# A change to a kernel

A Trainium2 kernel in Tile for eight cores. Each change is traced through the code before it is run; then its result is given, and at the end why.

## The inputs

From the reference program:

~~~python
D_MODEL = 1024
BATCH = 1
SEQ = 512
DEPTH = 2
N_HEADS = 8
Q_LORA = 256
KV_LORA = 128
QK_NOPE = 64
QK_ROPE = 32
QK_DIM = QK_NOPE + QK_ROPE
V_DIM = 64
ATTN_WIDTH = N_HEADS * V_DIM
ROPE_THETA = 10000.0
Q_BLOCK = 128
D_SSM = 512
GROUP_CH = 16
N_GROUPS = D_SSM // GROUP_CH
STATE = 64
DT_MIN = 0.001
DT_MAX = 0.1
D_FF = ((8 * D_MODEL + 3 * 256 - 1) // (3 * 256)) * 256
IN_COLS = Q_LORA + KV_LORA + QK_ROPE + D_SSM + 2 * D_MODEL
EPS = 1e-6
kernel_name = "mla_s5_gated_hybrid_encoder"
~~~

The reference program's inputs, by name, type and shape, before any split over the cores:

~~~text
x: bfloat16 [1, 512, 1024]
norm1_g: bfloat16 [2, 1024]
w_in: bfloat16 [2, 1024, 2976]
q_lat_g: bfloat16 [2, 256]
w_uq: bfloat16 [2, 256, 768]
kv_lat_g: bfloat16 [2, 128]
w_uk: bfloat16 [2, 128, 512]
w_uv: bfloat16 [2, 128, 512]
q_norm_g: bfloat16 [2, 96]
k_norm_g: bfloat16 [2, 96]
w_attn_up: bfloat16 [2, 512, 1024]
ssm_lam_re: bfloat16 [2, 2, 32, 64]
ssm_lam_im: bfloat16 [2, 2, 32, 64]
ssm_log_dt: bfloat16 [2, 2, 32]
ssm_b_re: bfloat16 [2, 2, 32, 64, 16]
ssm_b_im: bfloat16 [2, 2, 32, 64, 16]
ssm_c_re: bfloat16 [2, 2, 32, 16, 64]
ssm_c_im: bfloat16 [2, 2, 32, 16, 64]
ssm_d: bfloat16 [2, 512]
w_glu: bfloat16 [2, 512, 2048]
w_o: bfloat16 [2, 1024, 1024]
norm2_g: bfloat16 [2, 1024]
w_ffn_gate: bfloat16 [2, 1024, 2816]
w_ffn_up: bfloat16 [2, 1024, 2816]
w_ffn_down: bfloat16 [2, 2816, 1024]
~~~

## The kernel

This version passes the check below. Parts that the changes do not touch are left out, as marked.

~~~python
import math
from contextlib import ExitStack
import ml_dtypes
import numpy as np
import concourse.bass as bass
from concourse import mybir
ALU = mybir.AluOpType
AF = mybir.ActivationFunctionType
AX = mybir.AxisListType
BF = mybir.dt.bfloat16
F32 = mybir.dt.float32
FH = mybir.dt.float16
G8 = [list(range(8))]
A = ("core_a", "core_b", "hbm")
EPS = 1e-6
NL = 2
# ... lines 17 to 36 left out
def _consts():
# ... lines 38 to 54 left out
    ch = 8.0 * np.arange(64)
# ... lines 56 to 67 left out
def kernel(tc, ins, outs):
    nc = tc.nc
    V, S, T, D = nc.vector, nc.scalar, nc.tensor, nc.sync
# ... lines 71 to 82 left out
    P = InOrder()
# ... lines 84 to 89 left out
    with ExitStack() as es:
        cp = es.enter_context(tc.sbuf_pool(name="cp", bufs=1))
        wp = es.enter_context(tc.sbuf_pool(name="wp", bufs=1))
        sp = es.enter_context(tc.sbuf_pool(name="sp", bufs=1))
        wk = es.enter_context(tc.sbuf_pool(name="wk", bufs=1))
        ps = es.enter_context(tc.psum_pool(name="ps", bufs=3))
        def mm(nm):
            return ps.tile([128, 512], F32, name=nm, tag="mm", bufs=3)
        def sm(nm, shape=(128, 512), dt=F32):
            return ps.tile(list(shape), dt, name=nm, tag="sm", bufs=3)
        def bb(nm, shape=(128, 512), dt=F32):
            return ps.tile(list(shape), dt, name=nm, tag="bb", bufs=2)
# ... lines 102 to 115 left out
        xb = cp.tile([128, 512], BF, name="xb")
        for ch in range(2):
            D.dma_start(out=xb[ch * 64:ch * 64 + 64, :], in_=ins["x"][0][:, ch * 512:ch * 512 + 512])
        cf = cp.tile([128, cf_np.shape[1]], F32, name="cf")
        S.dma_start(out=cf[:], in_=cf_d[:])
        lamin = cp.tile([16, 2, 2, 64], BF, name="lamin")
        for z, nm in enumerate(("ssm_lam_re", "ssm_lam_im")):
            S.dma_start(out=lamin[:, z], in_=ins[nm][:, :, :, :].rearrange("l d g p -> (l d g) p").unsqueeze(1).to_broadcast([16, 2, 64]))
        ldt = cp.tile([128, 16], BF, name="ldt")
        P.dma_start(out=ldt[:], in_=ins["ssm_log_dt"][:, :, :].rearrange("l d g -> (l d g)").partition_broadcast(128))
        bst = wp.tile([16, 3, 1024], BF, name="bst", tag="wfd")
        for z, nm in enumerate(("ssm_b_re", "ssm_b_im", "ssm_b_re")):
# ... lines 128 to 141 left out
        qkg = cp.tile([128, NL, 2, 96], BF, name="qkg")
        ropet = cp.tile([128, 64], F32, name="ropet")
# ... lines 144 to 146 left out
        wlat, wug, wuq, wuk, wuv, wau, wgl, wo, wfu, wfd = ({} for _ in range(10))
        def wsl(l):
            return ins["w_in"][l].rearrange("(k p) c -> p k c", p=128)
        def load_lat(l, h):
            if h == 0:
                wlat[l] = wp.tile([128, 8, 416], BF, name=f"wlat{l}", tag="wlat")
            return [D.dma_start(out=wlat[l][:, h * 4:h * 4 + 4, :], in_=wsl(l)[:, h * 4:h * 4 + 4, 0:416])]
# ... lines 154 to 174 left out
        def load_o(l):
            t = wo[l] = wp.tile([128, 8, 1024], BF, name=f"wo{l}", tag="wo")
            wsrc = ins["w_o"][l].rearrange("(k p) c -> p k c", p=128)
            return [D.dma_start(out=t[:, h * 2:h * 2 + 2], in_=wsrc[:, h * 2:h * 2 + 2]) for h in range(4)]
# ... lines 179 to 191 left out
        def load_gx():
            for ch in range(2):
                D.dma_start(out=gx[ch * 64:ch * 64 + 64, :], in_=ins["norm1_g"][0:1, ch * 512:ch * 512 + 512].partition_broadcast(64))
# ... lines 195 to 197 left out
        def behind(dmas, mm_):
            for d in dmas:
                tc.add_manual_dep(d.ins, mm_.ins.name,
                                  mybir.DependencyInfo(mybir.DependencyClass.Sync, mybir.DependencyReason.DATA))
        load_gx()
        load_lat(0, 0)
        pid = D.partition_id()
        load_lat(0, 1)
# ... lines 206 to 210 left out
        for z, nm in ((0, "ssm_c_re"), (1, "ssm_c_im"), (2, "ssm_c_re")):
            D.dma_start(out=cin[:, :, z, :], in_=ins[nm][:, :, :, :, :].rearrange("l d g c p -> (g c) (l d) p"))
        D.dma_start(out=ropet[:], in_=rope_d[bass.ds(pid * 128, 128), :])
        D.dma_start(out=qkg[:, :, 0, :], in_=ins["q_norm_g"][:, :].partition_broadcast(128))
        D.dma_start(out=qkg[:, :, 1, :], in_=ins["k_norm_g"][:, :].partition_broadcast(128))
        D.dma_start(out=din[:], in_=ins["ssm_d"][:, :].rearrange("l (g c) -> (l g) c", c=16).unsqueeze(1).to_broadcast([8, 8, 16]))
        load_u(0)
        D.dma_start(out=cb[:], in_=cb_d[:])
        xr = xb
# ... lines 220 to 230 stand in the diff
        lam = cp.tile([128, 2, 16], F32, name="lam")
        dt = cp.tile([128, 16], F32, name="dt")
        are = cp.tile([128, 16], F32, name="are")
        tht = cp.tile([128, 16], F32, name="tht")
        dcol = cp.tile([128, 8], F32, name="dcol")
# ... lines 236 to 238 left out
        def tab_lam():
            plam = bb("plam", (128, 2, 16), BF)
# ... lines 241 to 253 left out
        def tab_small(l):
# ... lines 255 to 260 left out
            V.tensor_scalar(r9[:], t9[:], MAGIC, MAGIC, op0=ALU.add, op1=ALU.subtract)
# ... lines 262 to 281 left out
        def tab_rnd(l, E):
            turn, rnd = st["turn"], st["rnd"]
            E.tensor_scalar(rnd[:], turn[:], MAGIC, MAGIC, op0=ALU.add, op1=ALU.subtract)
            E.tensor_tensor(turn[:], turn[:], rnd[:], op=ALU.subtract)
        def tab_sin(l):
            turn, rnd = st["turn"], st["rnd"]
            sinR = st["sinR"] = cp.tile([128, 8, 64], FH, name=f"sinR{l}", tag="sinR")
            S.activation(rnd[:], turn[:], AF.Sin, scale=math.pi)
            S.activation(sinR[:], turn[:], AF.Sin, scale=s2pi)
            S.activation(rnd[:], rnd[:], AF.Square)
# ... lines 292 to 299 left out
        def tab_rot(l):
            cosR = st["cosR"] = cp.tile([128, 8, 64], FH, name=f"cosR{l}", tag="cosR")
            if l == 0:
                S.activation(cosR[:], st["rnd"][:], AF.Copy, scale=-2.0, bias=1.0)
            else:
                P.tensor_scalar(cosR[:], st["rnd"][:], -2.0, 1.0, op0=ALU.mult, op1=ALU.add)
# ... lines 306 to 313 left out
        def tab_b(l, E, mid=None):
# ... lines 315 to 337 left out
        def tab_bb(l):
# ... lines 339 to 349 left out
            V.tensor_tensor(bb1[:], bb1[:], tb[:], op=ALU.add)
# ... lines 351 to 353 left out
        def tab_in(z):
            if z == 0:
                st["pb"] = bb("pb", (128, 2, 16, 16), BF)
            pb = st["pb"]
            if z < 2:
                if z == 1:
                    pass
                for c in range(16):
                    T.transpose(pb[:, z, c, :], bst[:, z:z + 2, :].rearrange("a z f -> a (z f)")[:, c::16], ident[0:16, 0:16])
                return
            bxy = cp.tile([128, 2, 16, 16], BF, name="bxy")
            S.copy(bxy[:].rearrange("p z c a -> p (z c a)"), pb[:].rearrange("p z c a -> p (z c a)"))
            st["bx"], st["by"] = bxy[:, 0], bxy[:, 1]
        def tab_c0():
            pc = st["pc"] = bb("pc", (128, 2, 4, 64), BF)
            for ld in range(4):
                for z in range(2):
                    T.transpose(pc[:, z, ld, :], cin[:, ld, z:z + 2, :].rearrange(fl), ident[0:64, 0:64])
        def tab_c1(nms):
            pc = st["pc"]
            for nm, z, sc in (("c1", 0, sgn2), ("c2", 1, -1.0), ("c1s", 0, -1.0), ("c2s", 1, sgn)):
                if nm in nms:
                    t = st[nm] = cp.tile([128, 16, 16], BF, name=nm)
                    S.activation(t[:].rearrange(fl), pc[:, z].rearrange(fl), AF.Copy, scale=sc)
# ... lines 378 to 385 stand in the diff
            for g in range(4):
                if l == 0:
                    S.activation(dgc[:, g, :], ident, AF.Copy, scale=dcol[:, g:g + 1])
                else:
                    P.tensor_scalar_mul(dgc[:, l * 4 + g, :], ident, dcol[:, l * 4 + g:l * 4 + g + 1])
        def tab_wb(l, z, E, ds=range(2)):
            if z == 0 and ds[0] == 0:
                st["wb"] = cp.tile([128, 8, 8, 16], FH, name=f"wb{l}", tag="wb")
            if ds[0] == 0:
                st[f"wt{z}"] = cp.tile([128, 8, 8, 16], FH, name=f"wt{z}_{l}", tag=f"wt{z}")
            t = st[f"wt{z}"]
            pw_, bb_ = ((st["pr"], st["bb1"]), (st["pi"], st["bb2"]))[z]
            for d in ds:
                ks = slice(7, None, -1) if d == 0 else slice(8, 0, -1)
                E.tensor_tensor(t[:, d * 4:d * 4 + 4], pw_[:, d * 4:d * 4 + 4, ks].unsqueeze(3).to_broadcast(s4),
                                bb_[:, :, d * 4:d * 4 + 4].rearrange("p c a -> p a c").unsqueeze(2).to_broadcast(s4), op=ALU.mult)
        def tab_wsum(l, E):
# ... lines 403 to 418 stand in the diff
            c = st[GSP[nm][z]]
            GB[(l, nm, z)] = t
            r = []
            for ds in (slice(0, 4), slice(4, 8)) if E is P else (slice(0, 8),):
                sh = [128, ds.stop - ds.start, 9, 16]
                r.append(E.tensor_tensor(t[:, ds], (st["pr"], st["pi"])[z][:, ds].unsqueeze(3).to_broadcast(sh),
                                         c[:, l * 8 + ds.start:l * 8 + ds.stop].unsqueeze(2).to_broadcast(sh), op=ALU.mult))
            return r
        def tab_ga(l, nm, E):
            _, _, op, dst = GSP[nm]
            t = dst[l] = cp.tile(sh9, FH, name=f"g{nm}{l}", tag=f"g{nm}")
            E.tensor_tensor(t[:], st[f"g{nm}0"][:], st[f"g{nm}1"][:], op=op)
# ... lines 431 to 437 stand in the diff
                for ti in range(8):
                    bpf = bpad[:, g, (7 - ti) * 16:(7 - ti) * 16 + 128]
                    bpb = bpad[:, 4 + g, (7 - ti) * 16:(7 - ti) * 16 + 128]
                    T.matmul(pT[:, o + ti * 16:o + 128], lhsT=bpf, rhs=ga[:, g, 0:8 - ti, :].rearrange(fl), start=(ti == 0), stop=False)
                    if ti == 0:
                        T.matmul(pT[:, o:o + 128], lhsT=ident, rhs=dgc[:, l * 4 + g, :], start=False, stop=False)
                    T.matmul(pT[:, o:o + (ti + 1) * 16], lhsT=bpb, rhs=ga[:, 4 + g, 8 - ti:9, :].rearrange(fl), start=False, stop=(ti == 7))
        def tab_tg(l):
            tg = TG[l] = cp.tile([128, 4, 128], FH, name=f"tg{l}", tag="tg")
            S.copy(tg[:].rearrange(fl), st["pT"][:])
        def split(src, nm, tag, shape, eng=None):
            hi = wk.tile(shape, FH, name=f"{nm}hi", tag=f"{tag}hi")
            lo = wk.tile(shape, FH, name=f"{nm}lo", tag=f"{tag}lo")
            if eng is None:
                S.copy(hi[:], src)
# ... lines 453 to 457 left out
        def warm(n):
# ... lines 459 to 461 left out
            dm = mm(f"warm{nwarm[0]}")
            for _ in range(n):
                T.matmul(dm[:], lhsT=xb[:, 0:128], rhs=xb[:], start=True, stop=True)
        def spare(pt_, n):
            for _ in range(n):
                T.matmul(pt_[:, 256:512], lhsT=xb[:, 0:128], rhs=xb[:, 0:256], start=True, stop=True)
        def fill(w):
            w() if callable(w) else warm(w)
        def norm(xr, n, l, nm, prec, w=(0, 0)):
# ... lines 471 to 478 left out
            rs = wk.tile([128, 1], F32, name=f"rs{nm}", tag="rs")
# ... lines 480 to 488 left out
            allx = []
            def tr(z, src, h):
                hs = slice(h * 256, h * 256 + 256)
                ov = owns[z][:].rearrange("p k r -> p (k r)")
# ... lines 493 to 497 left out
            allx = [wk.tile([128, 8, 256], FH, name=f"allx{nm}{h}", tag=f"allx{h}") for h in range(2)]
            own_h = [tr(0, xh, h) for h in range(2)]
            with tc.collective(replica_groups=G8, shared_outs=[a_[:] for a_ in allx], sems=2, stream="x") as cc:
                incs = [cc.remote_dma_broadcast_einops(allx[h][:], own_h[h], remote_sem=cc.sems[h], repeat="R p f -> S p R f")
                        for h in range(2)]
                for h in range(2):
                    cc.wait_inc(cc.sems[h], incs[h], acquire=[allx[h][:]])
# ... lines 505 to 509 left out
        def bcast(out_, in_, pat, rearr=False, stream="s", own=None, **sizes):
            own = own if own is not None else out_
            with tc.collective(replica_groups=G8, shared_outs=[own], sems=1, stream=stream) as cc:
                (r,) = cc.sems
                kw = {"rearrange" if rearr else "repeat": pat}
                if sizes:
                    kw["sizes"] = sizes
                inc = cc.remote_dma_broadcast_einops(out_, in_, remote_sem=r, **kw)
                cc.wait_inc(r, inc, acquire=[own])
        class Deferred:
            def __init__(self, n, l, nm, rs, s_prev, base):
                self.n, self.l, self.nm = n, l, nm
                self.s = wk.tile([128, 1], F32, name=f"s{nm}", tag="dsc", bufs=2)
                if s_prev is None:
                    P.tensor_scalar_min(self.s[:], rs[:], 1.0)
                else:
                    P.tensor_scalar(self.s[:], rs[:], s_prev[:], 1.0, op0=ALU.mult, op1=ALU.min)
                self.es = wk.tile([128, 1], F32, name=f"es{nm}", tag="des", bufs=2)
                P.tensor_scalar(self.es[:], self.s[:], self.s[:], EPS, op0=ALU.mult, op1=ALU.mult)
                self.hs = wk.tile([128, 1], F32, name=f"hs{nm}", tag="dhs", bufs=2)
                P.tensor_scalar_mul(self.hs[:], self.s[:], 0.5)
                self.bs = base
            def base(self):
                self.x = wk.tile([128, 512], F32, name=f"xs{self.nm}", tag="xsc")
                S.activation(self.x[:], self.bs[:], AF.Copy, scale=self.s[:])
            def add(self, p0, p1, cs, src):
                V.scalar_tensor_tensor(self.x[p0:p1, cs], src, self.hs[p0:p1], self.x[p0:p1, cs], op0=ALU.mult, op1=ALU.add)
            def alloc(self):
                nm = self.nm
                self.own = wk.tile([128, 8, 64], FH, name=f"own{nm}", tag="own0")
                self.allx = [wk.tile([128, 8, 256], FH, name=f"allx{nm}{h}", tag=f"allx{h}") for h in range(2)]
            def half(self, h):
                ks = slice(h * 4, h * 4 + 4)
                pt = ps.tile([128, 4, 64], F32, name=f"pt{self.nm}{h}", tag="mm", bufs=3)
                for b in range(2):
# ... lines 545 to 558 stand in the diff
                scr = wk.tile([128, 256], BF, name=f"scr{self.nm}{h}", tag="tz")
                S.activation(scr[:], self.x[:, h * 256:h * 256 + 256], AF.Square, accum_out=self.ss[:, h:h + 1])
            def rms(self):
                nm = self.nm
                pss = sm(f"pss{nm}")
# ... lines 564 to 566 left out
                V.tensor_scalar(ms[:], pss[:, 0:1], 1.0 / 1024, self.es[:], op0=ALU.mult, op1=ALU.add)
                rs = self.rs = wk.tile([128, 1], F32, name=f"rs{nm}", tag="rs")
                P.tensor_tensor(rs[:], ms[:], mhalf[:, 0:1], op=ALU.pow)
                return m_
            def factor(self):
# ... lines 572 to 579 stand in the diff
                nm = self.nm
                self.c = wk.tile([128, 8, 64], F32, name=f"call{nm}", tag="call")
                bcast(self.c[:], self.row[:], "R p f -> S p R f", False, "c")
                self.cf = self.c[:].rearrange("p r f -> p (r f)")
            def column(self):
                self.col = wk.tile([128, 4], F32, name=f"ccol{self.nm}", tag="ccol")
                bcast(self.col[:], self.rs[0:64, :], "R (q i) f -> S (R i) (q f)", False, "cc", own=self.col[:], q=4, i=16)
        def xk(allx, kk):
            return allx[kk // 4][:].rearrange("p r (k f) -> p r k f", k=4)[:, :, kk % 4, :]
        KORD = [(b * 2 + ch, ch * 4 + b) for b in range(4) for ch in range(2)]
        W = {"n1": (6, 6), "n2": (7, 7), "lat1": 3, "wo": 9, "ffn": 12}
# ... lines 591 to 596 left out
        for l in range(NL):
            prec = l == 0
            if l == 0:
                owns, allx, low, rs1 = norm(xr, 0, l, f"a{l}", prec, (3, pre0))
            else:
                owns, allx = [nd.own], nd.allx
            pl = (mm if l else sm)(f"pl{l}")
            no = len(owns)
            def lat_mm(z, ks, first, last):
                own = owns[z]
                for i, (kx, kw) in enumerate(ks):
                    st_, sp_ = first and i == 0, last and i == len(ks) - 1
# ... lines 609 to 611 left out
            if l == 0:
# ... lines 613 to 620 left out
                nf = Deferred(1, 0, "f0", rs1, None, xr)
                nf.base()
                mlat = lat_mm(1, KL, False, True)
                tab_in(0)
                load_g2()
                load_gates(0)
            else:
# ... lines 628 to 636 stand in the diff
                for i, (kx, kw) in list(enumerate(KORD))[i0:i1]:
                    m_ = T.matmul(pu[0:64, :], lhsT=wug[l][:, kw, 0:64], rhs=xk(allx, kx), start=(i == 0), stop=(i == 7))
                return m_
            tgate, pgts = {}, {}
            def gate(z, i0=0, i1=8):
                if i0 == 0:
                    pgts[z] = (mm, sm)[z](f"pgt{l}{z}")
                for i, (kx, kw) in list(enumerate(KORD))[i0:i1]:
                    m_ = T.matmul(pgts[z][:], lhsT=wug[l][:, kw, 64 + z * 128:192 + z * 128], rhs=xk(allx, kx), start=(i == 0), stop=(i == 7))
                return m_
            def gate_t(z):
                t_ = tgate[z] = wk.tile([128, 512], FH, name=f"tg{l}{z}", tag=f"tgate{z}")
                if l == 0:
                    S.activation(t_[:], pgts[z][:], AF.Tanh, scale=0.5)
                else:
                    gs = wk.tile([128, 512], F32, name=f"gs{z}", tag="zs")
                    V.tensor_tensor(gs[:], pgts[z][:], nd.cf, op=ALU.mult)
                    S.activation(t_[:], gs[:], AF.Tanh, scale=0.5)
            def gate_u(z):
                t_ = tgate[z]
                V.tensor_scalar(t_[:], t_[:], 1.0, (1.0, 0.25)[z], op0=ALU.add, op1=ALU.mult)
            lscr = wk.tile([128, 256], BF, name=f"lscr{l}", tag="lscr")
            lss = wk.tile([128, 2], F32, name=f"lss{l}", tag="lss")
            krp = wk.tile([128, 32], F32, name=f"krp{l}", tag="krp")
            krs = wk.tile([128, 1], F32, name=f"krs{l}", tag="krs")
# ... lines 662 to 664 left out
            if l:
                rsx = wk.tile([128, 1], F32, name="rsx", tag="rsx")
                P.tensor_tensor(rsx[:], nd.rs[:], nd.rs[:], op=ALU.mult)
# ... lines 668 to 671 left out
            for rows, cols, n in ((slice(0, 64), slice(0, 256), 256), (slice(64, 128), slice(0, 128), 128)):
                if l == 0:
                    V.tensor_tensor(lat32[rows, 0:n], pl[rows, cols], glat[rows, l, 0:n], op=ALU.mult)
                else:
                    V.scalar_tensor_tensor(lat32[rows, 0:n], pl[rows, cols], nd.rs[rows], glat[rows, l, 0:n], op0=ALU.mult, op1=ALU.mult)
            for rows in (slice(0, 64), slice(64, 128)):
                V.tensor_copy(krr[rows], pl[64:128, 128:160])
# ... lines 679 to 686 stand in the diff
                else:
# ... lines 688 to 697 stand in the diff
                plt2 = ps.tile([128, 64], FH, name=f"plu{l}{z}", tag="mm", bufs=3)
                for k in range(2):
# ... lines 700 to 702 left out
                V.tensor_copy(latT[:, 2], plt2[:])
                V.tensor_copy(latT[:, 0:2], plt[:])
# ... lines 705 to 715 stand in the diff
            pv = sm(f"pv{l}")
            for hh in range(2):
# ... lines 718 to 727 left out
            qst = wk.tile([128, 8], F32, name=f"qst{l}", tag="qst")
            qrs = wk.tile([128, 8], F32, name=f"qrs{l}", tag="qrs")
# ... lines 730 to 749 stand in the diff
            V.reduce_sum(qst[:, 4:8], qscr[:, 384:640].rearrange("p (h d) -> p h d", h=4), axis=AX.X)
            V.tensor_scalar(qst[:, 4:8], qst[:, 4:8], krs[:], 1.0 / 96, op0=ALU.add, op1=ALU.mult)
            V.tensor_scalar_add(qst[:, 4:8], qst[:, 4:8], le[:, 1:2])
            P.tensor_tensor(qrs[:, 4:8], qst[:, 4:8], mhalf[:, 4:8], op=ALU.pow)
            V.reduce_sum(qst[:, 0:4], qscr[:, 0:384].rearrange("p (h d) -> p h d", h=4), axis=AX.X)
# ... lines 755 to 783 stand in the diff
                for g in range(4):
                    for tau in range(8):
                        T.matmul(pug[:, g * 64:g * 64 + 64], lhsT=eg[0:64, g, (7 - tau) * 16:(7 - tau) * 16 + 128],
                                 rhs=ut[:].rearrange("p (n t) -> p t n", t=8)[:, tau, :], start=(tau == 0), stop=(tau == 7))
# ... lines 788 to 790 left out
            V.tensor_tensor(k1[:], pk[:, 0:256].rearrange("p (h d) -> p h d", h=4),
                            qkg[:, l, 1, 0:64].unsqueeze(1).to_broadcast([128, 4, 64]), op=ALU.mult)
# ... lines 793 to 795 left out
            V.tensor_tensor(q1[:, :, 0:64], pqv[:, :, 0:64], qkg[:, l, 0, 0:64].unsqueeze(1).to_broadcast([128, 4, 64]), op=ALU.mult)
# ... lines 797 to 799 left out
            V.tensor_tensor(kf[:, :, 64:96], kr1[:].unsqueeze(1).to_broadcast([128, 4, 32]),
                            qrs[:, 4:8].unsqueeze(2).to_broadcast([128, 4, 32]), op=ALU.mult)
            kqp = {}
            def kq_split(nm):
                kqp[nm] = split(kqf[nm][:], f"{nm}f{l}", f"{nm}s", [128, 4, 96]) if prec else [kqf[nm]]
            def kq_send(nm):
                parts = kqp[nm]
                np_ = len(parts)
                ksend = wk.tile([96, 2, 4, np_, 64], FH, name=f"{nm}snd{l}", tag=f"{nm}snd")
                for y, qp in enumerate(parts):
                    pqk = sm(f"p{nm}{l}{y}", (128, 4, 2, 64), FH)
# ... lines 811 to 815 left out
                    else:
                        kqp[nm + "c"] = S.copy(dst, pqk[0:96])
                kt = wk.tile([96, np_, 8, 64], FH, name=f"{nm}t{l}", tag=f"{nm}t")
                bcast(kt[:], ksend[:].rearrange("p h j z f -> p (h j) z f"), "R p S z f -> S p z R f", True, f"{nm}t")
                return kt
            pug = ssm_shuffle()
# ... lines 822 to 836 stand in the diff
            V.tensor_tensor(q1[:, :, 64:96], q1[:, :, 64:96], qtmp[:], op=ALU.add)
# ... lines 838 to 850 stand in the diff
                    for l2 in range(NL):
# ... lines 852 to 859 stand in the diff
            for dg in range(8):
# ... lines 861 to 870 stand in the diff
            sR = st["sinR"][:].rearrange(fl)
# ... lines 872 to 877 left out
            def att_s(t):
                pS_ = pSs[t] = mm(f"pS_{l}{t}")
# ... lines 880 to 886 left out
            def att_x(t):
# ... lines 888 to 891 left out
                S.activation(pe[:], pSs[t][:], AF.Exp, bias=nmx[:], accum_out=sme[:])
# ... lines 893 to 899 left out
            def att_p(t):
                pe, _, dgs = pes[t]
                pp = sm(f"pp{l}{t}")
# ... lines 903 to 906 left out
            def att_c(t):
                pT_ = wk.tile([128, 512], FH, name=f"pT_{l}{t}", tag="pT_", bufs=2)
                S.copy(pT_[:], pes[t][3][:])
                pes[t].append(pT_)
            def att_o(t):
                po = sm(f"po{l}{t}")
# ... lines 913 to 919 left out
                if t % 2:
                    oa = wk.tile([128, 4, 256], FH, name=f"oa{l}{t // 2}", tag=f"oa{t // 2}")
# ... lines 922 to 930 stand in the diff
            V.tensor_tensor_scan(zs[:], st["dec"][:].rearrange(fl), za[:], 0.0, op0=ALU.mult, op1=ALU.add)
# ... lines 932 to 934 left out
            if l == 0:
                tab_t(0, range(4))
                tab_tg(0)
            att_s(1)
# ... lines 939 to 944 stand in the diff
                T.matmul(py[:, o:o + 64], lhsT=TG[l][:, g, :], rhs=ug[:, g, :], start=True, stop=False)
# ... lines 946 to 951 left out
            S.activation(y2[:], py[:, 0:256], AF.Square)
            att_x(1)
            V.tensor_scalar(y2[:], y2[:], 0.044715, 1.0, op0=ALU.mult, op1=ALU.add)
            V.tensor_tensor(y2[:], y2[:], py[:, 0:256], op=ALU.mult)
            att_n(0)
# ... lines 957 to 967 stand in the diff
                for g in range(4):
# ... lines 969 to 972 left out
            att_c(1)
# ... lines 974 to 978 left out
            bcast(ya[:].rearrange("p j f -> p (j f)"), yt[:], "R (i j) f -> S (R i) (j f)", False, "y", own=ya[:], j=4, i=16)
            att_o(0)
            att_n(3)
            att_o(1)
# ... lines 983 to 998 stand in the diff
            tz = wk.tile([128, 512], FH, name=f"tz{l}", tag="tz")
            b1 = wk.tile([128, 512], FH, name=f"b1{l}", tag="b1")
            c1 = wk.tile([128, 512], FH, name=f"c1_{l}", tag="xl")
            HS = [slice(0, 256), slice(256, 512)]
# ... lines 1003 to 1005 left out
            for h in range(2):
# ... lines 1007 to 1009 left out
                V.scalar_tensor_tensor(b1[:, HS[h]], tz[:, HS[h]], 1.0, c1[:, HS[h]], op0=ALU.add, op1=ALU.mult)
            for h in range(2):
                for j in range(4):
                    m_ = T.matmul(pa[h][:, HS[h]], lhsT=wau[l][:, j, :], rhs=oas[h][:, j, :], start=(j == 0), stop=(j == 3))
                if h == 0:
                    behind(t_f[8:], m_)
                V.tensor_tensor(a1[:, HS[h]], tgate[0][:, HS[h]], pa[h][:, HS[h]], op=ALU.mult)
            V.tensor_tensor(mT[:].rearrange(fl), a1[:], b1[:], op=ALU.add)
            warm(W["wo"])
# ... lines 1019 to 1047 stand in the diff
            if l + 1 < NL:
                nd = Deferred(0, l + 1, "a1", nf.rs, nf.s, x2)
            def ffn_tables():
                tab_small(l + 1)
                tab_rnd(l + 1, V)
                tab_den(l + 1)
                tab_sin(l + 1)
                tab_cos(l + 1)
                tab_b(l + 1, V)
                tab_bb(l + 1)
                nd.base()
                tab_wb(l + 1, 1, P)
# ... lines 1060 to 1065 left out
            pgu = [[(mm, bb)[f](f"pgu{l}{f}{z}") for z in range(2)] for f in range(2)]
# ... lines 1067 to 1071 left out
            for f in range(2):
                for z in range(2):
                    m_ = up(pgu[f][z], f, z, 0, 4)
# ... lines 1075 to 1080 stand in the diff
                            ffn_tables()
            tts, gcs = [], []
            def f_g(f):
# ... lines 1084 to 1086 left out
                V.tensor_tensor(gc[0:fw], pgu[f][0][0:fw], nf.cf[0:fw], op=ALU.mult)
# ... lines 1088 to 1090 left out
            def f_t(f):
                fw = FT[f]
                V.scalar_tensor_tensor(gcs[f][0:fw], tts[f][0:fw], 1.0, gcs[f][0:fw], op0=ALU.add, op1=ALU.mult)
# ... lines 1094 to 1102 left out
            pgu.append([mm(f"pgu{l}20")])
# ... lines 1104 to 1108 left out
            if l + 1 < NL:
                behind(load_qkv(l + 1) + load_u(l + 1) + load_gates(l + 1) + load_o(l + 1), mark0)
# ... lines 1111 to 1124 left out
            dsums = [sm(f"dsum{l}{h}") for h in range(2)]
            last = l + 1 == NL
            if last:
                xo = wk.tile([128, 512], BF, name="xo", tag="xo")
            else:
                xr = sp.tile([128, 512], F32, name=f"xr{l + 1}", tag="xr")
            das = {}
            def down(p):
# ... lines 1133 to 1143 left out
                for q in range(4):
                    dmm(q, (2,) if p == 0 else (0, 1, 2))
                    if q % 2 == 0 and not (q == 2 and not last and p in (1, 2)):
                        V.tensor_scalar_mul(dp[:, q], pds[q][:, 0:256], nf.col[:, q:q + 1])
                    else:
                        S.activation(dp[:, q], pds[q][:, 0:256], AF.Copy, scale=nf.col[:, q:q + 1])
                da = das[p] = wk.tile([128, 4, 256], FH, name=f"da{l}{p}", tag="da", bufs=3)
                bcast(da[:].rearrange(fl), dp[:].rearrange(fl), "R (S i) f -> S (R i) f", True, f"d{p}", own=da[:], i=16)
            def dsm(p):
                n, c0 = p // 2, (p % 2) * 256
                hn, cs = slice(n * 64, n * 64 + 64), slice(c0, c0 + 256)
                dsum = dsums[p % 2]
                for q in range(4):
                    T.matmul(dsum[hn, cs], lhsT=sel[:, q, :], rhs=das[p][:, q], start=(q == 0), stop=(q == 3))
                if not last:
                    nd.add(n * 64, n * 64 + 64, cs, dsum[hn, cs])
                else:
                    V.scalar_tensor_tensor(xo[hn, cs], dsum[hn, cs], 0.5, x2[hn, cs], op0=ALU.mult, op1=ALU.add)
            def fin(p):
                    n, c0 = p // 2, (p % 2) * 256
                    hn, cs = slice(n * 64, n * 64 + 64), slice(c0, c0 + 256)
                    xa = xaw[hn, :, p * 256:p * 256 + 256]
                    bcast(xa, xo[hn, cs], "R p f -> S p R f", False, f"fin{p}")
                    ov = out[0].rearrange("(r j) (c f) -> c j r f", r=8, c=4)
# ... lines 1168 to 1201 stand in the diff
~~~

## The check

Each version is built for the chip and then run in the instruction-level simulator with its race detector on. The run must end, and the outputs must be finite and agree with the reference within bounds. A version can fail by a data race, a semaphore race, a deadlock, NaN or inf, wrong values, a read of memory that it has not written, or a refusal by the build. The simulator fills memory that was never written with NaN and refuses most reads of bytes that still belong to an earlier tile. Tile gives a tile its slot at its first write; tiles of one tag take their slots in the order in which the code first writes them, while other ready work may be reordered; a deadlock over slots is found when the kernel is built.

## Change 1, to the kernel above

~~~diff
--- before.py
+++ after.py
@@ -220,11 +220,11 @@
         identh = cp.tile([128, 128], FH, name="identh")
         cg = cp.tile([128, NL, 2, 32], F32, name="cg")
         sgt = cp.tile([128, NL, 2, 32], F32, name="sgt")
-        def rope_tables(l):
+        def rope_tables(l, E):
             for z in range(2):
-                P.tensor_tensor(cg[:, l, z, :], ropet[:, 0:32], qkg[:, l, z, 64:96], op=ALU.mult)
-                P.tensor_tensor(sgt[:, l, z, 0:16], ropet[:, 32:48], qkg[:, l, z, 80:96], op=ALU.mult)
-                P.tensor_tensor(sgt[:, l, z, 16:32], ropet[:, 48:64], qkg[:, l, z, 64:80], op=ALU.mult)
+                E.tensor_tensor(cg[:, l, z, :], ropet[:, 0:32], qkg[:, l, z, 64:96], op=ALU.mult)
+                E.tensor_tensor(sgt[:, l, z, 0:16], ropet[:, 32:48], qkg[:, l, z, 80:96], op=ALU.mult)
+                E.tensor_tensor(sgt[:, l, z, 16:32], ropet[:, 48:64], qkg[:, l, z, 64:80], op=ALU.mult)
         st = {}
         bpad = cp.tile([128, 8, 240], FH, name="bpad")
         V.memset(bpad[:], 0.0)
@@ -378,8 +378,7 @@
         def tab_d():
             pcd = bb("pcd", (128, 8), BF)
             T.transpose(pcd[:], din[:].rearrange(fl), ident[0:8, 0:8])
-            S.copy(dcol[:], pcd[:])
-            tab_dg(0)
+            st["pcd"] = pcd
         S1, TG, GA, GB = {}, {}, {}, {}
         dgc = cp.tile([128, 8, 128], BF, name="dgc")
         def tab_dg(l):
@@ -403,16 +402,13 @@
             E.tensor_tensor(st["wb"][:], st["wt0"][:], st["wt1"][:], op=ALU.add)
         def tab_s1(l):
             wb = st["wb"]
-            s1 = S1[l] = cp.tile([128, 8, 192], FH, name=f"s1_{l}", tag="s1_")
+            s1 = S1[l] = cp.tile([128, 8, 128], FH, name=f"s1_{l}", tag="s1_")
             pS = bb(f"pS{l}", (128, 8, 128), FH)
             for dg in range(8):
                 T.transpose(pS[:, dg, :], wb[:, dg].rearrange(fl), identh[:])
             st["pS"] = pS
-            if l == 0:
-                tab_s1c(l)
         def tab_s1c(l):
-            S.copy(S1[l][:, :, 0:128], st["pS"][:])
-            S.copy(S1[l][:, :, 128:192], st["pS"][:, :, 0:64])
+            S.copy(S1[l][:], st["pS"][:])
         GSP = {"a": ("c1", "c2", ALU.add, GA), "b": ("c2s", "c1s")}
         def tab_gm(l, nm, z, E):
             t = st[f"g{nm}{z}"] = cp.tile(sh9, FH, name=f"gt{z}{nm}_{l}", tag=f"gt{z}{nm}")
@@ -431,7 +427,7 @@
         def tab_t(l, gs):
             ga = GA[l]
             if gs[0] == 0:
-                st["pT"] = bb(f"pT{l}")
+                st["pT"] = (bb if l else sm)(f"pT{l}")
             pT = st["pT"]
             for g in gs:
                 o = g * 128
@@ -545,14 +541,9 @@
                     T.transpose(pt[:, b * 2:b * 2 + 2].rearrange("p a b -> p (a b)"),
                                 self.x[:, h * 256 + b * 128:h * 256 + b * 128 + 128], identf[:])
                 V.tensor_tensor(self.own[:, ks], pt[:], gT[:, self.n, self.l, ks].unsqueeze(2).to_broadcast([128, 4, 64]), op=ALU.mult)
-            def send(self):
+            def send(self, h):
                 ov = self.own[:].rearrange("p k r -> p (k r)")
-                allx = self.allx
-                with tc.collective(replica_groups=G8, shared_outs=[a_[:] for a_ in allx], sems=2, stream="x") as cc:
-                    incs = [cc.remote_dma_broadcast_einops(allx[h][:], ov[:, h * 256:h * 256 + 256], remote_sem=cc.sems[h],
-                                                           repeat="R p f -> S p R f") for h in range(2)]
-                    for h in range(2):
-                        cc.wait_inc(cc.sems[h], incs[h], acquire=[allx[h][:]])
+                bcast(self.allx[h][:], ov[:, h * 256:h * 256 + 256], "R p f -> S p R f", False, f"x{h}")
             def square(self, h):
                 if h == 0:
                     self.ss = wk.tile([128, 2], F32, name=f"ss{self.nm}", tag="ss2")
@@ -572,8 +563,10 @@
                 nm = self.nm
                 dg = wk.tile([64, 64], F32, name=f"dg{nm}", tag="dgf")
                 V.tensor_scalar_mul(dg[:], identf[0:64, 0:64], self.rs[0:64])
-                pc_ = sm(f"pcr{nm}")
+                pc_ = self.pc = sm(f"pcr{nm}")
                 T.matmul(pc_[:, 0:64], lhsT=ones[:], rhs=dg[:], start=True, stop=True)
+            def factor_row(self):
+                nm, pc_ = self.nm, self.pc
                 self.row = wk.tile([128, 64], F32, name=f"row{nm}", tag="crow")
                 V.tensor_copy(self.row[:], pc_[:, 0:64])
             def factor_send(self):
@@ -628,9 +621,6 @@
                 nd.rms()
                 mlat = lat_mm(0, KORD, True, True)
                 nd.factor()
-                for h in range(2):
-                    hs = slice(h * 256, h * 256 + 256)
-                    V.scalar_tensor_tensor(xr[:, hs], dsums[h][:, hs], 0.5, x2[:, hs], op0=ALU.mult, op1=ALU.add)
             t_br = load_br(l)
             pu = (mm if l else bb)(f"pu{l}")
             def u_mm(i0, i1):
@@ -679,8 +669,8 @@
             lparts = split(lat32[:], f"lat{l}", "lat", [128, 256], V) if prec else [lat32]
             S.activation(lscr[64:128, 0:128], pl[64:128, 0:128], AF.Square, scale=128 ** -0.5, accum_out=lss[64:128, 1:2])
             S.activation(lscr[0:64], pl[0:64, 0:256], AF.Square, scale=1.0 / 16, accum_out=lss[0:64, 0:1])
-            V.tensor_copy(lss[0:64, 1:2], lss[64:128, 1:2])
-            V.tensor_copy(lss[64:128, 0:1], lss[0:64, 0:1])
+            P.tensor_copy(lss[0:64, 1:2], lss[64:128, 1:2])
+            P.tensor_copy(lss[64:128, 0:1], lss[0:64, 0:1])
             def lat_rs():
                 if l == 0:
                     P.tensor_scalar_add(lms[:], lss[:], EPS)
@@ -688,10 +678,11 @@
                     P.tensor_scalar(lms[:], lss[:], rsx[:], EPS, op0=ALU.mult, op1=ALU.add)
                 P.tensor_tensor(lrs[:], lms[:, 1:2].to_broadcast([128, 2]), ph[:], op=ALU.pow)
                 P.tensor_tensor(le[:], lms[:], e96[:], op=ALU.mult)
+            if l:
+                nd.factor_row()
+                nd.factor_send()
+                u_mm(0, 2)
             lat_rs()
-            if l:
-                nd.factor_send()
-                u_mm(0, 4)
             latTs = []
             for z, lp in enumerate(lparts):
                 plt = sm(f"plt{l}{z}", (128, 2, 64), FH)
@@ -705,11 +696,22 @@
                 latTs.append(latT)
             if l == 0:
                 P.tensor_scalar_mul(krp[:], krr[:], lrs[:, 0:1])
+                tab_b(0, V)
             else:
                 P.tensor_scalar(krp[:], krr[:], nd.rs[:], lrs[:, 0:1], op0=ALU.mult, op1=ALU.mult)
-            S.activation(lscr[:, 0:32], krp[:], AF.Square, accum_out=krs[:])
-            if l == 0:
-                tab_b(0, V)
+                for h in range(2):
+                    hs = slice(h * 256, h * 256 + 256)
+                    V.scalar_tensor_tensor(xr[:, hs], dsums[h][:, hs], 0.5, x2[:, hs], op0=ALU.mult, op1=ALU.add)
+                u_mm(2, 4)
+            kr1 = wk.tile([128, 32], F32, name=f"kr1{l}", tag="kr1")
+            ktmp = wk.tile([128, 32], F32, name=f"ktmp{l}", tag="ktmp")
+            def k_rope():
+                P.tensor_tensor(kr1[:], krp[:], cg[:, l, 1, :], op=ALU.mult)
+                P.tensor_tensor(ktmp[:, 0:16], krp[:, 16:32], sgt[:, l, 1, 0:16], op=ALU.mult)
+                P.tensor_tensor(ktmp[:, 16:32], krp[:, 0:16], sgt[:, l, 1, 16:32], op=ALU.mult)
+                P.tensor_tensor(kr1[:], kr1[:], ktmp[:], op=ALU.add)
+            if l:
+                k_rope()
             no = len(latTs)
             pk = sm(f"pk{l}")
             pq = sm(f"pq{l}")
@@ -730,20 +732,24 @@
             qscr = wk.tile([128, 640], F32, name=f"qscr{l}", tag="zs")
             S.activation(qscr[:, 384:640], pk[:, 0:256], AF.Square)
             S.activation(qscr[:, 0:384], pq[:, 0:384], AF.Square)
+            S.activation(lscr[:, 0:32], krp[:], AF.Square, accum_out=krs[:])
             if l:
                 u_mm(4, 8)
                 tab_s1(1)
+                gate(0, 0, 6)
+            else:
+                t_o = load_o(0)
+                behind(t_o[:2], u_mm(0, 8))
+                tab_in(1)
+                tab_c0()
+                tab_d()
                 gate(0, 0, 4)
-            else:
-                tab_c0()
-                tab_in(1)
             vs = wk.tile([64, 512], FH, name=f"vs{l}", tag="vs")
             S.activation(vs[:], pv[0:64, :], AF.Copy, scale=lrs[0:64, 1:2])
             if l:
                 tab_s1c(l)
+                tab_t(1, (2, 3))
                 tab_tg(l)
-                nf = Deferred(1, l, f"f{l}", nd.rs, nd.s, xr)
-                nf.base()
             vt = wk.tile([128, 4, 64], FH, name=f"vt{l}", tag="vt")
             bcast(vt[:].rearrange("p q f -> p (q f)"), vs[:], "R (q i) (S f) -> S (R i) (q f)", True, "v",
                   own=vt[:], q=4, i=16, f=64)
@@ -755,29 +761,27 @@
             V.tensor_scalar_add(qst[:, 0:4], qst[:, 0:4], le[:, 0:1])
             P.tensor_tensor(qrs[:, 0:4], qst[:, 0:4], mhalf[:, 0:4], op=ALU.pow)
             if l == 0:
-                rope_tables(0)
-            kr1 = wk.tile([128, 32], F32, name=f"kr1{l}", tag="kr1")
-            ktmp = wk.tile([128, 32], F32, name=f"ktmp{l}", tag="ktmp")
-            P.tensor_tensor(kr1[:], krp[:], cg[:, l, 1, :], op=ALU.mult)
-            P.tensor_tensor(ktmp[:, 0:16], krp[:, 16:32], sgt[:, l, 1, 0:16], op=ALU.mult)
-            P.tensor_tensor(ktmp[:, 16:32], krp[:, 0:16], sgt[:, l, 1, 16:32], op=ALU.mult)
-            P.tensor_tensor(kr1[:], kr1[:], ktmp[:], op=ALU.add)
+                rope_tables(0, V)
+                k_rope()
             ut = wk.tile([64, 512], FH, name=f"ut{l}", tag="ut")
             if l == 0:
+                S.copy(ut[:], pu[0:64, :])
                 tab_in(2)
-                t_o = load_o(0)
-                behind(t_o[:2], u_mm(0, 8))
                 tab_c1(("c1", "c2"))
-                S.copy(ut[:], pu[0:64, :])
+                tab_rnd(0, V)
+                tab_sin(0)
+                tab_rot(0)
                 tab_c1(("c2s", "c1s"))
-                gate(0, 0, 4)
-                tab_rnd(0, V)
+                S.copy(dcol[:], st["pcd"][:])
+                tab_dg(0)
                 tab_bb(0)
                 tab_wb(0, 1, V, (0,))
                 tab_wb(0, 1, P, (1,))
+                tab_wb(0, 0, V, (0,))
                 tab_gm(0, "a", 0, P)
             else:
                 V.tensor_tensor(ut[:], pu[0:64, :], nd.cf[0:64], op=ALU.mult)
+                nf = Deferred(1, l, f"f{l}", nd.rs, nd.s, xr)
                 tab_gm(1, "b", 0, P)
             def ssm_shuffle():
                 pug = bb(f"pug{l}")
@@ -822,15 +826,22 @@
             ug = wk.tile([128, 4, 64], FH, name=f"ug{l}", tag="ug")
             if l:
                 S.copy(ug[:].rearrange(fl), pug[:, 0:256])
+                gate(0, 6, 8)
+                gate(1, 0, 2)
             else:
-                tab_wb(0, 0, V)
+                tab_wb(0, 0, V, (1,))
             kq_split("k")
+            if l == 0:
+                tab_wsum(0, V)
             kT = kq_send("k")
             if l:
                 behind(tab_gm(1, "b", 1, P), kqp["kc"])
             else:
                 tab_gm(0, "a", 1, P)
                 S.copy(ug[:].rearrange(fl), pug[:, 0:256])
+                tab_s1(0)
+                tab_s1c(0)
+                gate(0, 4, 8)
             V.tensor_tensor(q1[:, :, 64:96], pqv[:, :, 64:96], cg[:, l, 0, :].unsqueeze(1).to_broadcast([128, 4, 32]), op=ALU.mult)
             V.tensor_tensor(qtmp[:, :, 0:16], pqv[:, :, 80:96], sgt[:, l, 0, 0:16].unsqueeze(1).to_broadcast([128, 4, 16]), op=ALU.mult)
             V.tensor_tensor(qtmp[:, :, 16:32], pqv[:, :, 64:80], sgt[:, l, 0, 16:32].unsqueeze(1).to_broadcast([128, 4, 16]), op=ALU.mult)
@@ -838,13 +849,10 @@
             V.tensor_tensor(qf[:], q1[:], qrs[:, 0:4].unsqueeze(2).to_broadcast([128, 4, 96]), op=ALU.mult)
             kq_split("q")
             if l == 0:
-                gate(0, 4, 8)
+                gate(1, 0, 4)
                 qT = kq_send("q")
-                tab_wsum(0, V)
-                tab_s1(0)
-                behind(tab_gm(0, "b", 0, P), kqp["qc"])
+                tab_gm(0, "b", 0, P)
                 tab_gm(0, "b", 1, P)
-                tab_d()
                 V.tensor_copy(identf[:], ident)
                 pg2 = sm("pg2", (128, 2, NL, 4, 2))
                 for n in range(2):
@@ -852,8 +860,6 @@
                         for b in range(4):
                             T.matmul(pg2[:, n, l2, b], lhsT=g2[:, n, l2, b * 128:b * 128 + 128], rhs=ident[0:2, 0:2], start=True, stop=True)
                 V.tensor_copy(gT[:].rearrange("p n l k -> p (n l k)"), pg2[:].rearrange("p n l b c -> p (n l b c)"))
-                tab_sin(0)
-                tab_rot(0)
                 tab_ga(0, "a", V)
             pz1 = bb(f"pz1{l}")
             pz2 = bb(f"pz2{l}")
@@ -861,10 +867,15 @@
                 o = slice(dg * 64, dg * 64 + 64)
                 ur = ug[:, dg % 4, :] if dg < 4 else ug[:, dg % 4, ::-1]
                 T.matmul(pz1[:, o], lhsT=S1[l][:, dg, 0:128], rhs=ur, start=True, stop=True)
-                mpz = T.matmul(pz2[:, o], lhsT=S1[l][:, dg, 64:192], rhs=ur, start=True, stop=True)
+                T.matmul(pz2[0:64, o], lhsT=S1[l][:, dg, 64:128], rhs=ur, start=True, stop=True)
+                mpz = T.matmul(pz2[64:128, o], lhsT=S1[l][:, dg, 0:64], rhs=ur, start=True, stop=True)
             if l:
+                gate(1, 2, 6)
                 qT = kq_send("q")
-                mpz = gate(0, 4, 8)
+                nf.base()
+                mpz = gate(1, 6, 8)
+            else:
+                gate(1, 4, 8)
             t_f = load_f(l)
             behind((t_o[2:] if l == 0 else t_br) + t_f[:8], mpz)
             cR = st["cosR"][:].rearrange(fl)
@@ -922,9 +933,9 @@
                     bcast(oa[:].rearrange("p j f -> p (j f)"), oT[:], "R (i j) f -> S (R i) (j f)", False, f"o{t // 2}",
                           own=oa[:], j=4, i=16)
                     oas.append(oa)
-            gate(1)
             if l == 0:
                 gate_t(0)
+                gate_t(1)
             V.tensor_tensor(za[:], pz1[:], cR, op=ALU.mult)
             V.tensor_tensor(zb[:], pz2[:], sR, op=ALU.mult)
             V.tensor_tensor(za[:], za[:], zb[:], op=ALU.add)
@@ -939,6 +950,8 @@
             py = bb(f"py{l}")
             pyt = bb(f"pyt{l}")
             att_x(0)
+            if l:
+                gate_t(0)
             ga = GA[l]
             for g in range(4):
                 o = g * 64
@@ -957,11 +970,13 @@
             att_s(3)
             att_p(0)
             S.activation(y2[:], y2[:], AF.Tanh, scale=math.sqrt(2 / math.pi))
+            att_c(0)
             yg = wk.tile([128, 4, 64], FH, name=f"yg{l}", tag="yg")
             V.scalar_tensor_tensor(yg[:].rearrange(fl), y2[:], 1.0, py[:, 0:256], op0=ALU.add, op1=ALU.mult)
             att_x(2)
             att_n(1)
-            att_c(0)
+            if l:
+                gate_t(1)
             spare(pyt, 3)
             pyv = pyt[0:64, :].rearrange("p (n t) -> p t n", t=8)
             for tau in range(8):
@@ -983,16 +998,11 @@
             att_c(2)
             att_p(3)
             att_c(3)
-            pa = [mm(f"pa{l}{h}") for h in range(2)]
-            for _ in range(4):
-                T.matmul(pa[0][:], lhsT=xb[:, 0:128], rhs=xb[:], start=True, stop=True)
             att_o(2)
             att_o(3)
-            if l:
-                gate_t(0)
-            gate_t(1)
             gate_u(0)
             gate_u(1)
+            pa = [mm(f"pa{l}{h}") for h in range(2)]
             pz = [bb(f"pzz{l}0"), bb(f"pzz{l}1"), sm(f"pzz{l}2")]
             a1 = wk.tile([128, 512], FH, name=f"a1{l}", tag="a1")
             mT = wk.tile([128, 8, 64], FH, name=f"mT{l}", tag="mT")
@@ -1019,29 +1029,31 @@
             mA = wk.tile([128, 8, 64], FH, name=f"mA{l}", tag="mA")
             bcast(mA[:], mT[:], "R p S f -> S p R f", True, "m")
             if l + 1 < NL:
-                rope_tables(l + 1)
+                rope_tables(l + 1, P)
                 tab_mag(l + 1)
                 tab_turn(l + 1)
                 tab_dg(l + 1)
-            pw = sm(f"pw{l}")
-            for k in range(8):
-                for ch in range(2):
-                    mpw = T.matmul(pw[ch * 64:ch * 64 + 64, :], lhsT=mA[:, k, :], rhs=wo[l][:, k, ch * 512:ch * 512 + 512],
-                             start=(k == 0), stop=(k == 7))
-                    if k == 0 and ch == 0 and l + 1 < NL:
-                        behind(load_lat(l + 1, 0) + load_lat(l + 1, 1), mpw)
+            pw = [sm(f"pw{l}{h}") for h in range(2)]
+            for h in range(2):
+                for k in range(8):
+                    for ch in range(2):
+                        mpw = T.matmul(pw[h][ch * 64:ch * 64 + 64, h * 256:h * 256 + 256], lhsT=mA[:, k, :],
+                                       rhs=wo[l][:, k, ch * 512 + h * 256:ch * 512 + h * 256 + 256], start=(k == 0), stop=(k == 7))
+                        if h == 0 and k == 0 and ch == 0 and l + 1 < NL:
+                            behind(load_lat(l + 1, 0) + load_lat(l + 1, 1), mpw)
             x2 = sp.tile([128, 512], F32, name=f"x2{l}", tag="x2")
             nf.alloc()
             for h in range(2):
                 hs = slice(h * 256, h * 256 + 256)
-                nf.add(0, 128, hs, pw[:, hs])
-            for h in range(2):
+                nf.add(0, 128, hs, pw[h][:, hs])
                 nf.half(h)
-            nf.send()
+                nf.send(h)
             allx2 = nf.allx
             for h in range(2):
                 nf.square(h)
-            V.scalar_tensor_tensor(x2[:], pw[:], 0.5, xr[:], op0=ALU.mult, op1=ALU.add)
+            for h in range(2):
+                hs = slice(h * 256, h * 256 + 256)
+                V.scalar_tensor_tensor(x2[:, hs], pw[h][:, hs], 0.5, xr[:, hs], op0=ALU.mult, op1=ALU.add)
             warm(4)
             nf.rms()
             warm(4)
@@ -1075,6 +1087,7 @@
                     if f == 0 and z == 0:
                         mark0 = m_
                         nf.factor()
+                        nf.factor_row()
                         nf.factor_send()
                         nf.column()
                         if l + 1 < NL:
@@ -1168,34 +1181,33 @@
                     (D if p % 2 == 0 else S).dma_start(out=ov[p], in_=xa)
             if last:
                 xaw = wp.tile([128, 8, 1024], BF, name="xaw", tag="wo")
-            down(0)
-            if not last:
+            if last:
+                down(0)
+                down(1)
+                down(2)
+                dsm(0)
+                down(3)
+                fin(0)
+                for p in range(1, 4):
+                    dsm(p)
+                    fin(p)
+            else:
+                down(0)
                 tab_wb(l + 1, 0, V, (1,))
-            down(1)
-            if not last:
+                down(2)
                 tab_wsum(l + 1, V)
-            down(2)
-            if not last:
+                down(1)
                 tab_ga(l + 1, "a", V)
-            dsm(0)
-            down(3)
-            if last:
-                fin(0)
-                dsm(1)
-                fin(1)
+                dsm(0)
+                down(3)
+                nd.alloc()
                 dsm(2)
-                fin(2)
-                dsm(3)
-                fin(3)
-            else:
+                nd.half(0)
+                nd.send(0)
+                nd.square(0)
                 dsm(1)
                 tab_t(1, (0, 1))
-                dsm(2)
-                nd.alloc()
                 dsm(3)
-                nd.half(0)
-                nd.square(0)
                 nd.half(1)
-                nd.send()
+                nd.send(1)
                 nd.square(1)
-                tab_t(1, (2, 3))
~~~

### Trace

1. Hunks in order.
   - `rope_tables` takes an engine.
   - `tab_d` only transposes into `pcd` (tag bb); the `dcol` copy moves.
   - `S1` shrinks from 192 to 128 columns; `tab_s1c` becomes one copy and is called separately.
   - `pT` of layer 0 goes to tag sm.
   - `send(h)` becomes one `bcast` per half on streams x0 and x1.
   - `factor` splits, adding `factor_row`.
   - The layer 1 `xr` sum moves after the `plt` work.
   - The `lss` copies go to Pool; `u_mm` is cut 2/2/4.
   - `k_rope`, `tab_b`, the `krs` square, `load_o`, `tab_in(1)`, `tab_c0` and `tab_d` move; `tab_t(1,(2,3))` moves into layer 1.
   - `gate(0)` and `gate(1)` are cut and moved; `nf` of layer 1 is built later.
   - `pz2` becomes two 64-column matmuls.
   - `gate_t` moves; the dummy matmuls into `pa[0]` go.
   - `pw` becomes two sm tiles.
   - The down tail runs 0, 2, 1, 3, and `nd.half`/`nd.send` interleave.

2. Pool copies: `P.tensor_copy(lss[0:64, 1:2], lss[64:128, 1:2])` and its mirror. Both operands are SBUF F32, starting at partitions 0 and 64, so no PSUM reaches Pool. Does a Pool core read what another just wrote? The first writes rows 0–63 column 1; the second reads rows 0–63 column 0, written by ScalarE. `lat_rs` then reads both results on Pool. The Trainium skill states that consecutive Pool instructions do not order its cores, so a semaphore is needed; Tile tracks that read-after-write on `lss` and emits it. Closed.

3. `S1` and `pz2`. The old columns 64:192 were [64:128] then a copy of [0:64]. The new code writes `pz2[0:64, o]` from 64:128 and `pz2[64:128, o]` from 0:64: the same values. Does the second `start=True` harm the first? The PSUM page of the Trainium skill gives the cleared zone as bank × the 32-row quadrants written; rows 64–127 are other quadrants, and each group is a single matmul. For dg=0, 3 and 7, o is 0, 192 and 448, ending at 512. Closed.

4. Tag bb in layer 0, two slots. After `plam`, first writes now run `pb` (`tab_in(0)`), `pu` (`u_mm(0, 8)`), `pc`, `pcd`, `pug`, `pS0`, `pz1`, `pz2`. Formerly `pc` came second. Can `pc` starve? It needs `pu` or `pb` freed. `S.copy(ut[:], pu[0:64, :])` needs only `u_mm`, earlier on TensorE; the `bxy` copy in `tab_in(2)` needs `tab_in(1)`, also issued before `tab_c0`. ScalarE work ahead of them (`qscr`, `vs`, the `krp` square) needs `pk`, `pq`, `pv` and Pool results, none behind `tab_c0`. So `pc` takes the slot of `pu`, `pcd` that of `pb`. `tab_c1` frees `pc`, `S.copy(dcol[:], st["pcd"][:])` frees `pcd`, and `pug` follows. `pS0` is copied at once by `tab_s1c(0)`; the `ug` copy frees `pug`. No cycle.

5. Tag sm in layer 0, three slots. At `kq_send("k")` `pq` is still held for the later `q1` reads; `pk` and `pv` give two slots for the two `pqk` parts. `pgt01` starts after the `q1` reads and holds one slot; the q parts and `pg2` use the other two. `gate_t(1)` frees it before `pT0`, which `tab_tg(0)` empties. Closed.

6. Tag sm across the layer boundary. `dsums[0]` and `dsums[1]` are now held past `nd.factor()`. The third slot goes `pss`, freed by `ms`; `pcr`, freed by `factor_row`; then `plt1`, freed by the `latT` copy. `factor_row` stands before the `plt` transposes in code, and needs only the `pcr` matmul. The `xr` sum then frees both `dsums` before `pk`, `pq` and `pv`. Three tiles suffice. `pgt11` starts at `gate(1, 0, 2)` when `pv` and `pk` are releasable; `pqk` for k takes the other, `pq` goes after `q1`. Closed.

7. Tag mm in layer 1: `pl`, `pu`, then `pgt0`. `pl` is consumed by the latent reads, `pu` by `ut`. `pgt0` now ends at `gate_t(0)` after `att_x(0)`, earlier than before, so attention scores get slots sooner. The `gs` tiles use tag zs, shared with `qscr`; whether the scan tile shares it is left out. ScalarE and VectorE work there needs scores and `nd.cf`, which arrive independently, besides the gate products and `pz1` and `pz2`, which TensorE writes earlier in code.

8. Gate coverage. Layer 0: gate 0 trips 0–3, 4–7; gate 1 trips 0–3, 4–7. Layer 1: gate 0 0–5, 6–7; gate 1 0–1, 2–5, 6–7. Each has one start at i=0 and one stop at i=7, in its own bank. `u_mm` runs 0–1, 2–3, 4–7. Complete.

9. Are values written before their new reads? `tab_wb(0, 0, V, (0,))` creates `wb` and `wt0`; the `(1,)` call reuses `wt0`; `tab_wsum(0, V)` follows both `wt1` halves. `dcol` is copied before `tab_dg(0)`. `tab_sin(0)` follows `tab_rnd(0, V)`, and `tab_rot(0)` follows that. `tab_bb(0)` follows `tab_in(2)`, which sets `bx` and `by`. `rope_tables(0, V)` precedes `k_rope()`; in layer 1 the tables come from `rope_tables(l + 1, P)`. `krs` is squared before the `qst` step. `nf` of layer 1 reads `nd.rs` and `nd.s` still live, and `nf.base()` reads `xr` after its sum. The bodies of some tables are left out; their printed inputs keep their order.

10. Sending halves. `half(0)` fills `own[:, 0:4]`, `send(0)` reads columns 0:256 of the flat view, exactly k 0–3; `half(1)` writes the other 256. Does a peer overwrite `allx0` while it is read? Each `bcast` lists it in `shared_outs` and acquires it after `wait_inc` on its own semaphore, so the two halves cannot satisfy each other's wait.

11. Down order. `da` has three slots: da0, da2, da1, then `dsm(0)` frees da0 before `down(3)`. `dsm(0)` and `dsm(2)` fill rows 0–63 and 64–127 of columns 0:256 in `dsums[0]`, and `nd.half(0)` comes after both; 1 and 3 precede `nd.half(1)`. The last layer keeps the old order. `pT1` opens in bb after `down(3)` and stays until `tab_tg(1)`; `pS1` uses the other slot and `tab_s1c(1)` empties it before `pug`. `tab_t(1,(2,3))` still precedes `tab_tg(1)`.

12. `pw`: half h writes columns h*256 to h*256+255 of its own bank from matching `wo` columns; `nf.add` and the `x2` sum read the same slices. Two sm slots plus `pss` make three. `pa` without the dummy matmuls is first written by real starts.

13. Weighing: no fault remains. The riskiest new accesses are the reordered bb sequence of layer 0, closed by the copies of `ut` and `bxy`, and the `dsums` held past `nd.factor()`, closed by `factor_row` before `plt`. The leftover doubt is scratch tags in unseen lines. The forecast is a pass.

Verdict before the run: it passes the check (chance of passing: 80 in 100).

### Result

The version passed the check.

## Why change 1 passed

A near version read memory that it had not written, or went out of bounds:

~~~text
concourse.bass_interp.WorkerFailure: Worker process crashed during simulation: 3 (exit code 1), 6 (exit code 1), 7 (exit code 1)
Worker 3 raised RuntimeError: Attempt to read data for sbuf tensor cg_175 (id: 33) accessed memory that's uninitialized
(The other workers' errors are in this exception's `raised`, and on stderr.)
~~~

From that version to this one:

~~~diff
--- before.py
+++ after.py
@@ -762,4 +762,5 @@
             P.tensor_tensor(qrs[:, 0:4], qst[:, 0:4], mhalf[:, 0:4], op=ALU.pow)
             if l == 0:
+                rope_tables(0, V)
                 k_rope()
             ut = wk.tile([64, 512], FH, name=f"ut{l}", tag="ut")
@@ -768,5 +769,4 @@
                 tab_in(2)
                 tab_c1(("c1", "c2"))
-                rope_tables(0, V)
                 tab_rnd(0, V)
                 tab_sin(0)
~~~

The easiest place to break was the rope work, which the change splits: `rope_tables` becomes an engine-parametrised function and the four Pool operations on `kr1` and `ktmp` move into `k_rope()`, whose first line reads `cg[:, l, 1, :]`. In layer 1 the tables are written a layer ahead by `rope_tables(l + 1, P)`. In layer 0 the only writer of layer 0's part of `cg` and `sgt` is `rope_tables(0, V)`, and it stands on the line before `k_rope()`. Tile orders a read behind the writes already traced, so VectorE's table is finished before Pool reads it.

The near version differs only in this: `k_rope()` came first and the same call stood after `tab_c1(("c1", "c2"))`. No earlier write of `cg` existed for the read to depend on, and worker 3 reported `cg_175` as uninitialized. The message names the tensor, not the reader; but the repair moves the call only past `k_rope()`, the `ut` copy, `tab_in(2)` and `tab_c1`, and of these only `k_rope()` reads `cg`. Workers 6 and 7 also crashed, with their errors not shown. The old kernel was protected by calling `rope_tables(0)` directly before those four lines.

The deciding rule, that a read must follow its write in code order, comes from the way Tile traces accesses, and the message shows its breach.

The other moves close on printed lines: bb slots through the `ut` and `bxy` copies, the sm slots around the held `dsums` through `factor_row` and then the `xr` sum, which frees them.

The trace in hindsight. The forecast was right. Step 9 decided it: "`rope_tables(0, V)` precedes `k_rope()`" is exactly the pair of lines whose swap broke the near version. The closing step ranked the bb order and the held `dsums` as riskier; the run settles both for the simulator, as it does the unseen scratch tags. Step 7 is incomplete: its order for tag mm in layer 1, `pl`, `pu`, then `pgt0`, leaves out `plt2`, which is first written between `pu` and `pgt0` and is freed by the copy into `latT[:, 2]`. Recounted: gate trips of 4+4 in layer 0, and 6+2 and 2+4+2 in layer 1; `u_mm` 2+2+4; three `da` buffers for pieces 0, 2, 1 before `dsm(0)` frees one. Steps 7 and 9 left hidden table bodies and scan tiles open. On a chip: not run.

To carry over. When a change moves a table's writer or turns its readers into a function called elsewhere per layer, check for each layer that the writing call stands before the first reading call; a dependency is drawn only on a write already issued in code order.
